# A change to a kernel

A Trainium2 kernel in raw Bass. Each change is traced through the code before it is run; then its result is given, and at the end why.

## The inputs

From the reference program:

~~~python
D_MODEL = 1024
BATCH = 1
SEQ = 128
DEPTH = 2
DEC_BATCH = 1
DEC_SEQ = 512
PAST_LEN = 256
GRID_W = 64
MIX_WIDTH = D_MODEL
ATT_WIDTH = MIX_WIDTH // 2
CONV_WIDTH = MIX_WIDTH - ATT_WIDTH
N_ATT_HEADS = 4
V_HEAD_DIM = ATT_WIDTH // N_ATT_HEADS
QK_HEAD_DIM = V_HEAD_DIM // 2
N_CONV_GROUPS = 8
CONV_K = 3
ROPE_BASE = 10000.0
D_FF = 2816
N_EXPERTS = 8
TOP_K = 2
D_FF_EXPERT = 1408
N_DENSE = (DEPTH + 1) // 2
N_MOE = DEPTH // 2
N_MOD = 6
Q_BLOCK = 128
NORM_EPS = 1e-6
IN_COLS = 3 * ATT_WIDTH + 3 * CONV_WIDTH
kernel_name = 'hybrid_diffattn_shortconv_prefix_dit_step'
_drawn_inputs = setup_inputs
def setup_inputs(seed: int = 0) -> dict:
    key = jax.random.key(seed)
    ks = jax.random.split(key, 21)
    f32 = jnp.float32
    def nrm(k, shape, s):
        return jax.random.normal(k, shape, f32) * s
    return {
        'x_prompt': nrm(ks[0], (BATCH, SEQ, D_MODEL), 1.0),
        'x_sample': nrm(ks[1], (DEC_BATCH, DEC_SEQ, D_MODEL), 1.0),
        'cache_k': nrm(ks[2], (DEC_BATCH, DEPTH, PAST_LEN, N_ATT_HEADS, 2, QK_HEAD_DIM), 1.0),
        'cache_v': nrm(ks[3], (DEC_BATCH, DEPTH, PAST_LEN, N_ATT_HEADS, V_HEAD_DIM), 1.0),
        'c': nrm(ks[4], (DEC_BATCH, D_MODEL), 1.0),
        'c_ctx': nrm(ks[5], (D_MODEL,), 1.0),
        'w_ada': nrm(ks[6], (DEPTH, D_MODEL, N_MOD * D_MODEL), 0.5 * D_MODEL ** -0.5),
        'b_ada': nrm(ks[7], (DEPTH, N_MOD * D_MODEL), 0.01),
        'norm_mix_g': 1.0 + nrm(ks[8], (DEPTH, D_MODEL), 0.02),
        'norm_ffn_g': 1.0 + nrm(ks[9], (DEPTH, D_MODEL), 0.02),
        'w_in': nrm(ks[10], (DEPTH, D_MODEL, IN_COLS), D_MODEL ** -0.5),
        'lambda_qk': nrm(ks[11], (DEPTH, 4, QK_HEAD_DIM), 0.1),
        'subln_g': 1.0 + nrm(ks[12], (DEPTH, V_HEAD_DIM), 0.02),
        'conv_w': nrm(ks[13], (DEPTH, CONV_K, CONV_WIDTH), CONV_K ** -0.5),
        'w_out': nrm(ks[14], (DEPTH, MIX_WIDTH, D_MODEL), MIX_WIDTH ** -0.5),
        'w_gu_dense': nrm(ks[15], (N_DENSE, D_MODEL, 2 * D_FF), D_MODEL ** -0.5),
        'w_down_dense': nrm(ks[16], (N_DENSE, D_FF, D_MODEL), D_FF ** -0.5),
        'w_router': nrm(ks[17], (N_MOE, D_MODEL, N_EXPERTS), D_MODEL ** -0.5),
        'w_gu_moe': nrm(ks[18], (N_MOE, N_EXPERTS, D_MODEL, 2 * D_FF_EXPERT), D_MODEL ** -0.5),
        'w_down_moe': nrm(ks[19], (N_MOE, N_EXPERTS, D_FF_EXPERT, D_MODEL), D_FF_EXPERT ** -0.5),
        'final_g': 1.0 + nrm(ks[20], (D_MODEL,), 0.02),
    }
def setup_inputs(seed=0):
    import zlib
    import numpy as np
    out = dict(_drawn_inputs(seed))
    spreads = {}
    factors = {'norm_mix_g': 2.804,
     'norm_ffn_g': 3.576,
     'subln_g': 24.885,
     'final_g': 8.812,
     'cache_k': 8.0,
     'cache_v': 8.0}
    for name, (base, spread) in spreads.items():
        noise = np.random.default_rng([zlib.crc32(name.encode()), seed]).standard_normal(out[name].shape)
        drawn = base * np.exp(spread * noise) if base else spread * noise
        out[name] = __import__('jax').numpy.asarray(drawn.astype(out[name].dtype))
    for name, factor in factors.items():
        out[name] = (out[name] * factor).astype(out[name].dtype)
    return out
~~~

## The kernel

This version passes the check below. Parts that the changes do not touch are left out, as marked.

~~~python
from contextlib import ExitStack
import concourse.bass as bass
from concourse import mybir
P = 128
D = 1024
KB = D // P
CTX, LAT, PAST = 128, 512, 256
T = CTX + LAT
HALF = T // 2
TT = T // P
NKEY = LAT + PAST
KCOLS = T + PAST
KT = KCOLS // P
LAYERS = 2
HEADS, QK, VH = 4, 64, 128
CONV_BLOCKS = 4
EXPERTS = 8
CAP = 256
ROUNDS = -(-T // CAP)
ST = CAP // P
FF = 1408
FB = FF // P
EPS = 1e-6
CHUNK = 8 * P
RAW, SPLIT = 6, 3
ADA_CH, IN_CH, OUT_CH, UNIT_CH = 48, 24, 8, 33
LAM_INIT = [0.8 - 0.6 * 2.718281828459045 ** (-0.3 * l) for l in range(LAYERS)]
SWAP = [(i + 16) % 32 for i in range(32)]
# ... lines 29 to 32 left out
ALU = mybir.AluOpType
ACT = mybir.ActivationFunctionType
AX = mybir.AxisListType.X
SEGMENTS = [(0, slice(0, CTX), slice(0, CTX), 0), (0, slice(CTX, HALF), slice(CTX, HALF), 1),
            (1, slice(0, HALF), slice(HALF, T), 1)]
TOKENS_OF = [(slice(0, CTX), 0), (slice(CTX, T), 1)]
def unit_groups():
    groups = []
    for c in range(2 * FB):
        groups.append((c, c, True, True, [(i, i) for i in range(KB)]))
    pieces = [(d, k) for d in range(KB) for k in range(FB)]
    for c in range(FB):
        part = [(i, *pieces[8 * c + i]) for i in range(8)]
        for d in sorted({p[1] for p in part}):
            mine = [(i, k) for i, dd, k in part if dd == d]
            groups.append((2 * FB + c, 2 * FB + d, mine[0][0] == 0, mine[-1][1] == FB - 1, mine))
    return groups
UNIT = unit_groups()
EXPERT = [("gather", i, i, None) for i in range(2)] + [("turn", i, 2 + i, None) for i in range(ST)] \
    + [("scatter", d, 4 + d, None) for d in range(KB)] + [("gu", c, 12 + c, c) for c in range(2 * FB)] \
    + [("down", k, 34, 2 * FB + k) for k in range(FB)]
EXPERT_BLOCKS = 36
EXPERT_OPERANDS = 2 + FB + ST
ADA_FIRST = [("rows", 0, k, k) for k in range(KB)] + [("rows", 1, 0, KB), ("turn", 0, 0, None)] \
    + [("rows", 1, k, KB + k) for k in range(1, KB - 1)] + [("norm", 0, 0, None)] \
    + [("rows", 1, KB - 1, 2 * KB - 1), ("spread", 0, 0, None), ("turn", 1, 0, None)]
ADA_BLOCK = {("rows", 0): 0, ("rows", 1): 1, ("turn", 0): 2, ("turn", 1): 3, ("norm", 0): 4, ("spread", 0): 4}
# ... lines 60 to 74 left out
DENSE = mingle([("unit", u, i) for u in range(2) for i in range(len(UNIT))], range(5, 9),
               lambda i: i > 0 and i % len(UNIT) < 2 * FB)
IN_KINDS = [("k", j) for j in range(4)] + [("q", j) for j in range(4)] + [("v", j) for j in range(4)] \
    + [("gc", j) for j in range(4)] + [("xin", j) for j in range(4)] + [("gb", j) for j in range(4)]
IN_SEQ = {l: [] for l in range(LAYERS)}
# ... lines 80 to 86 left out
def numbered(seq):
    out, c = [], 0
    for item in seq:
        has = item[1] == "rows" if item[0] == "ada" else item[0] == "unit" and UNIT[item[2]][2] \
            or item[0] not in ("turn", "unit")
        out.append((item, c if has else None))
        c += has
    return out, c
def blocks_of(seq):
    at, count, out = {}, 0, []
    for item in seq:
        key = item if item[0] == "ada" else (item[1], UNIT[item[2]][1])
        if key not in at:
            at[key] = count
            count += 1
        out.append(at[key])
    return out, count
IN_ITEMS = {l: numbered(IN_SEQ[l]) for l in range(LAYERS)}
DENSE_ITEMS = numbered(DENSE)
DENSE_BLOCKS = blocks_of(DENSE)
def plan():
    at, n, q, g = {}, 0, 0, 0
    for l in range(LAYERS):
# ... lines 110 to 115 left out
        else:
            steps += [("route", 0, 3 + TT, 3 + TT),
                      ("ffn", ROUNDS * EXPERTS * UNIT_CH, ROUNDS * EXPERTS * len(EXPERT),
                       ROUNDS * EXPERTS * EXPERT_BLOCKS),
                      ("last", 0, KB, KB)]
        for name, dn, dq, dg in steps:
            at[l, name] = (n, q, g)
            n, q, g = n + dn, q + dq, g + dg
    at["final"] = (n, q, g)
    return at
AT = plan()
NORM_AT = [(0, ADA_FIRST.index(("norm", 0, 0, None)), ADA_BLOCK["norm", 0]), AT[0, "norm2"], AT[1, "norm1"],
           AT[1, "norm2"], AT["final"]]
SPREAD_AT = [ADA_FIRST.index(("spread", 0, 0, None))] + [_at[1] + 1 for _at in NORM_AT[1:]]
STEPS = [(h, t, 0, CTX) if t == 0 else (h, t, CTX, NKEY) for h in range(HEADS) for t in range(TT)]
NS = len(STEPS)
def hybrid_step(nc, xT, condT, ada_w, in_w, out_w, gu_w, down_w, router_w, b_ada, g_mix, g_ffn, g_fin, lam_qk,
                subln, conv_w, kcT, vc, cos, sin, ident, iota, below, moe_down_w, y, newk, newv):
    with ExitStack() as ctx:
        def sb(name, shape, dt=F32, c=ctx):
            return c.enter_context(nc.sbuf_tensor(name, shape, dt))
        def sem(name):
            return ctx.enter_context(nc.semaphore(name))
        x = sb("x", [P, KB, T])
        a_hi = sb("a_hi", [P, KB, T], F32R)
        a_lo = sb("a_lo", [P, KB, T], F32R)
        raw = sb("raw", [P, RAW, CHUNK])
        w_hi = sb("w_hi", [P, SPLIT, CHUNK], F32R)
        w_lo = sb("w_lo", [P, SPLIT, CHUNK], F32R)
        st = sb("st", [P, 2, T])
        tt = sb("tt", [P, 2, T])
        sq = sb("sq", [P, 2, T])
# ... lines 148 to 153 left out
        ones = sb("ones", [P, P])
        idn = sb("idn", [P, P])
        cond = sb("cond", [P, KB, 2])
        cs = sb("cs", [P, KB, 2])
# ... lines 158 to 163 left out
        gfin = sb("gfin", [P, KB])
        lq = sb("lq", [P, LAYERS, 4 * QK])
        lp = sb("lp", [P, 2 * QK])
        lsum = sb("lsum", [P, 2])
        lexp = sb("lexp", [P, 2])
# ... lines 169 to 189 left out
        before = sb("before", [P, TT + 1, EXPERTS])
# ... lines 191 to 198 left out
            kT = sb("kT", [P, HEADS, KCOLS], c=mix)
            qT = sb("qT", [P, HEADS, T], c=mix)
# ... lines 201 to 203 left out
            pT = sb("pT", [P, 2, NKEY], c=mix)
            with ExitStack() as vs:
                vT = sb("vT", [P, HEADS, T], c=vs)
            pr = sb("pr", [P, 2, 2, NKEY], c=mix)
# ... lines 208 to 225 left out
        ps = ctx.enter_context(nc.psum_tensor("ps", [P, 4, 2, 512], F32))
        S = ps[:, 0:3].rearrange("p a b c -> p a (b c)")
        PT = ps[:, 3].rearrange("p b c -> p (b c)")[:, 0:NKEY]
        OT = ps[:, 3, 1, NKEY - 512:512].rearrange("p (a b) -> p a b", a=2)
# ... lines 230 to 253 left out
        ahi_done = sem("ahi_done")
        alo_done = sem("alo_done")
        kq_raw = sem("kq_raw")
        kq_ready = sem("kq_ready")
        vt_ready = sem("vt_ready")
        gcx_ready = sem("gcx_ready")
        conv_ready = sem("conv_ready")
        vtok_ready = sem("vtok_ready")
        row_done = sem("row_done")
        lam_sum = sem("lam_sum")
        lam_exp = sem("lam_exp")
        scores_done = sem("scores_done")
        max_done = sem("max_done")
        exp_done = sem("exp_done")
        comb_done = sem("comb_done")
        tr_done = sem("tr_done")
        pt_ready = sem("pt_ready")
        pv_done = sem("pv_done")
        att_ready = sem("att_ready")
        att_sq = sem("att_sq")
        att_root = sem("att_root")
        att_norm = sem("att_norm")
        silu_done = sem("silu_done")
        t_done = sem("t_done")
        dv_ready = sem("dv_ready")
        ev_ready = sem("ev_ready")
        lgT_ready = sem("lgT_ready")
        mask_ready = sem("mask_ready")
        most_ready = sem("most_ready")
        gates_set = sem("gates_set")
        gates_hi = sem("gates_hi")
        gates_ready = sem("gates_ready")
# ... lines 286 to 307 left out
        def _(sp):
            def load(n, src, it=0, per=0):
                if n >= RAW:
                    sp.wait_ge(lo_done, n - RAW + 1 + per * it)
                sp.dma_start(raw[:, n % RAW, :], src).then_inc(raw_full[n % RAW], 16)
            def load_cache(l):
                sp.dma_start(kT[:, :, T:KCOLS], kcT[l]).then_inc(cache_in[l], 16)
                sp.dma_start(vtok[:, TT:KT, :], vc[l]).then_inc(cache_in[l], 16)
            sp.dma_start(cond[:], condT).then_inc(cond_in, 16)
# ... lines 317 to 328 left out
            for l in range(LAYERS):
                w = 0
                for item, c in IN_ITEMS[l][0]:
                    if c == RAW:
# ... lines 333 to 335 left out
                        else:
                            sp.wait_ge(pv_done, l * NS)
                            sp.wait_ge(mm_done, AT[l, "norm1"][1])
                        load_cache(l)
# ... lines 340 to 348 left out
                sp.wait_ge(kq_raw, 8 * l + 4)
                sp.dma_start(newk[l], kT[:, :, 0:CTX]).then_inc(k_out, 16)
                sp.wait_ge(vt_ready, 4 * (l + 1))
                sp.dma_start(newv[l], vT[:, :, 0:CTX]).then_inc(v_out, 16)
# ... lines 353 to 363 left out
                    def experts(first):
                        with sp.Fori(0, EXPERTS // 2) as it:
                            for c in range(2, 2 * UNIT_CH + 2):
                                u, cc = c // UNIT_CH, c % UNIT_CH
                                e = 2 * it + u
                                src = gu_w[2 * FB * (2 + e) + cc] if cc < 2 * FB else moe_down_w[e, cc - 2 * FB]
                                load(n + c, src, first + it, 2 * UNIT_CH)
# ... lines 371 to 384 left out
        def _(pe):
            def open_block(g, it=0, per=0):
                if g >= 4:
                    pe.wait_ge(blk_free, g - 3 + per * it)
            def product(out, wsl, opnd_hi, opnd_lo, first, last):
                s, i = wsl
                whi = w_hi[:, s, i * P:(i + 1) * P]
                wlo = w_lo[:, s, i * P:(i + 1) * P]
                for w, o, f, e in ((whi, opnd_hi, first, False), (whi, opnd_lo, False, False),
                                   (wlo, opnd_hi, False, last)):
                    for hf in range(2):
                        ins = nc.tensor.matmul(out[:, hf, 0:HALF], w, o[:, hf * HALF:(hf + 1) * HALF],
                                               start=f, stop=e)
                return ins
            def project_out(l, opnd):
                n0, q0, g0 = AT[l, "out"]
                order = [4, 5, 6, 7, 0, 1, 2, 3]
                two_blocks([(n0, g0), (n0 + 1, g0 + 1)], opnd, order, HEADS, KB)
                for c in range(2, OUT_CH):
                    pe.wait_ge(lo_done, n0 + c + 1)
                    open_block(g0 + c)
                    for j, k in enumerate(order):
                        ins = product(ps[:, (g0 + c) % 4], ((n0 + c) % SPLIT, k), a_hi[:, k, :], a_lo[:, k, :],
                                      j == 0, j == KB - 1)
                    ins.then_inc(mm_done, 1)
            def sums_of(g, col, parts):
                for t in range(TT):
                    for squares in parts:
                        ins = nc.tensor.matmul(ps[:, g % 4, 0, col + t:col + t + 1], squares[:, t * P:(t + 1) * P],
                                               ones[:, 0:1], start=squares is parts[0], stop=squares is parts[-1])
                ins.then_inc(mm_done, 1)
            def spread(g, d):
                for hf in range(2):
                    ins = nc.tensor.matmul(ps[:, g % 4, hf, 0:HALF], ones[:], d[:, hf * HALF:(hf + 1) * HALF],
                                           start=True, stop=True)
                ins.then_inc(mm_done, 1)
            def norm_sums(i):
                n0, q0, g0 = NORM_AT[i]
                open_block(g0)
                pe.wait_ge(ss_add, KB * (i + 1))
                sums_of(g0, 0, [ss[:], sq[:, (KB - 1) % 2, :]])
            def norm_spread(i):
                pe.wait_ge(diag_ready, i + 1)
                spread(NORM_AT[i][2], diag[:].rearrange("p t c -> p (t c)"))
            def weigh_conditions(n, g, first, last):
                pe.wait_ge(lo_done, n + 1)
                k = first[1]
                for w in (w_hi, w_lo):
                    for hf in range(2):
                        ins = nc.tensor.matmul(ps[:, g % 4, hf, :], cs4[:, k, :],
                                               w[:, n % SPLIT, hf * 512:(hf + 1) * 512],
                                               start=(first[0] and w is w_hi), stop=(last and w is w_lo))
                ins.then_inc(mm_done, 1)
            def turn_rows(g, count):
                pe.wait_ge(row_done, count)
                open_block(g)
                for j in range(KB):
                    ins = nc.tensor.transpose(ps[:, g % 4, 0, 4 * j:4 * j + 4], mrow[0:4, j * P:(j + 1) * P],
                                              idn[0:4, 0:4])
                ins.then_inc(mm_done, 1)
            def two_blocks(blocks, opnd, order, j0=0, j1=KB):
                if j0 == 0:
                    for n, g in blocks:
                        pe.wait_ge(lo_done, n + 1)
                        open_block(g)
                for j in range(j0, j1):
                    k = order[j]
                    pe.wait_ge(alo_done, opnd + j + 1)
                    for n, g in blocks:
                        ins = product(ps[:, g % 4], (n % SPLIT, k), a_hi[:, k, :], a_lo[:, k, :], j == 0, j == KB - 1)
                        if j == KB - 1:
                            ins.then_inc(mm_done, 1)
            pe.wait_ge(ones_set, 1)
            for l in range(LAYERS):
# ... lines 459 to 477 left out
                for b, (item, c) in enumerate(IN_ITEMS[l][0]):
                    if b < 2:
                        continue
                    kind, j = item[0], item[1]
                    if kind == "ada":
                        if c is None:
                            turn_rows(g0 + b, item[2] + 1)
                        else:
                            open_block(g0 + b)
                            weigh_conditions(n0 + c, g0 + b, (True, item[3]), True)
                        continue
                    if kind != "turn":
                        pe.wait_ge(lo_done, n0 + c + 1)
                    open_block(g0 + b)
                    if kind == "turn":
                        pe.wait_ge(vt_ready, 4 * l + j + 1)
                        for t in range(TT):
                            ins = nc.tensor.transpose(ps[:, (g0 + b) % 4, t // 4, (t % 4) * P:(t % 4 + 1) * P],
                                                      vT[:, j, t * P:(t + 1) * P], idn[:])
                    else:
                        for k in range(KB):
                            ins = product(ps[:, (g0 + b) % 4], ((n0 + c) % SPLIT, k), a_hi[:, k, :], a_lo[:, k, :],
                                          k == 0, k == KB - 1)
                    ins.then_inc(mm_done, 1)
                if l == 0:
                    pe.wait_ge(late_in, 16 * 10)
                pe.wait_ge(blk_free, g0 + len(IN_SEQ[l]))
                pe.wait_ge(kq_ready, 8 * (l + 1))
                pe.wait_ge(cache_in[l], 32)
                pe.wait_ge(vtok_ready, 4 * (l + 1))
                def scores(m):
                    if m >= 2 * NS:
                        return
                    h, t, k0, nk = STEPS[m // 2]
                    s = m % 2
                    if m >= 3:
                        pe.wait_ge(exp_done, 2 * l * NS + m - 2)
                    for c0 in range(0, nk, 512):
                        c1 = min(nk, c0 + 512)
                        ins = nc.tensor.matmul(S[:, m % 3, c0:c1], qT[QK * s:QK * (s + 1), h, t * P:(t + 1) * P],
                                               kT[QK * s:QK * (s + 1), h, k0 + c0:k0 + c1],
                                               start=True, stop=True)
                    ins.then_inc(scores_done, 1)
                def weigh_values(i):
                    h, t, k0, nk = STEPS[i]
                    pe.wait_ge(pt_ready, l * NS + i + 1)
                    for j in range(nk // P):
                        ins = nc.tensor.matmul(OT[:, i % 2, :], vtok[:, k0 // P + j, h * VH:(h + 1) * VH],
                                               pT[:, i % 2, j * P:(j + 1) * P], start=(j == 0), stop=(j == nk // P - 1))
                    ins.then_inc(pv_done, 1)
                for m in range(3):
                    scores(m)
                for i, (h, t, k0, nk) in enumerate(STEPS):
                    scores(2 * i + 3)
                    if i > 0:
                        weigh_values(i - 1)
                    scores(2 * i + 4)
                    pe.wait_ge(comb_done, l * NS + i + 1)
                    if i > 0:
                        pe.wait_ge(att_ready, l * NS + i)
                    for j in range(nk // P):
                        ins = nc.tensor.transpose(PT[:, j * P:(j + 1) * P], pr[:, i % 2, 0, j * P:(j + 1) * P], idn[:])
                    ins.then_inc(tr_done, 1)
                weigh_values(NS - 1)
                n0, q0, g0 = AT[l, "sub"]
                pe.wait_ge(att_ready, (l + 1) * NS)
                pe.wait_ge(pt_ready, (l + 1) * NS)
                pe.wait_ge(exp_done, 2 * (l + 1) * NS)
                on0, oq0, og0 = AT[l, "out"]
                first = [(on0, og0), (on0 + 1, og0 + 1)]
                order = [4, 5, 6, 7, 0, 1, 2, 3]
                for h in range(HEADS):
                    pe.wait_ge(att_sq, HEADS * l + h + 1)
                    sums_of(g0, TT * h, [sq[:, h % 2, :]])
                    if h % 2:
                        two_blocks(first, operand[l, "cat"], order, h - 1, h + 1)
                for h in range(HEADS):
                    pe.wait_ge(att_diag, HEADS * l + h + 1)
# ... lines 556 to 562 left out
                if l % 2 == 0:
                    two_blocks([(n0, g0), (n0 + 1, g0 + 1)], operand[l, "h2"], list(range(KB)))
                    for i, (item, c) in enumerate(DENSE_ITEMS[0]):
                        if i < 2:
                            continue
                        g = g0 + DENSE_BLOCKS[0][i]
                        if item[0] == "ada":
                            if c is None:
                                turn_rows(g, item[2] + 1)
                            else:
                                open_block(g)
                                weigh_conditions(n0 + c, g, (True, item[3]), True)
                            continue
                        u = item[1]
                        uc, b, new_chunk, end, pieces = UNIT[item[2]]
# ... lines 578 to 619 left out
                    def scatter(g, d, u, j=0, per=None):
                        for st_ in range(ST):
                            for part in (ey_hi, ey_lo):
                                for hf in range(2):
                                    ins = nc.tensor.matmul(ps[:, g % 4, hf, 0:HALF], part[:, st_, d * P:(d + 1) * P],
                                                           selT[:, u, st_, hf * HALF:(hf + 1) * HALF],
                                                           start=(st_ == 0 and part is ey_hi),
                                                           stop=(st_ == ST - 1 and part is ey_lo))
                        ins.then_inc(mm_done, 1)
# ... lines 629 to 686 left out
                    def experts(first):
                        with pe.Fori(0, EXPERTS // 2) as it:
                            for u in range(2):
                                expert(u, it, first + it)
# ... lines 691 to 708 left out
        def _(act):
            def split_hi(n, q, it=0, pern=0, perq=0):
                s = n % SPLIT
                act.wait_ge(raw_full[n % RAW], 16 * (n // RAW + 1) + 16 * (pern // RAW) * it)
                if q > 0:
                    act.wait_ge(mm_done, q + perq * it)
                nc.scalar.activation(w_hi[:, s, :], raw[:, n % RAW, :], ACT.Copy).then_inc(hi_done, 1)
            def square(i, kb, dst_sem=sq_done):
                m = KB * i + kb
                if i == 0:
                    act.wait_ge(x_in[kb], 16)
                else:
                    act.wait_ge(x_new, KB * (i - 1) + kb + 1)
                if m >= 2:
                    act.wait_ge(ss_add, m - 1)
                nc.scalar.activation(sq[:, m % 2, :], x[:, kb, :], ACT.Square).then_inc(dst_sem, 1)
            def root(i, width):
                n0, q0, g0 = NORM_AT[i]
                act.wait_ge(mm_done, q0 + 1)
                nc.scalar.activation(rms[:, 0, :], ps[:, g0 % 4, 0, 0:TT], ACT.Sqrt,
                                     bias=eps[:, 0:1], scale=1.0 / width).then_inc(root_done, 1)
            def modulate(i, opnd):
                l, which = i // 2, i % 2
                act.wait_ge(mod_ready, 2 * l + which + 1)
                for kb in range(KB):
# ... lines 734 to 744 left out
                    act.wait_ge(h_done, KB * i + kb + 1)
                    nc.scalar.activation(a_hi[:, kb, :], tt[:, kb % 2, :], ACT.Copy).then_inc(ahi_done, 1)
            def take_rows(grp, g0):
                nc.scalar.activation(mrow[0:4, :].rearrange("p (a b) -> p a b", a=2),
                                     ps[0:4, (g0 + ADA_BLOCK["rows", grp]) % 4, :, :], ACT.Copy).then_inc(row_done, 1)
            split_hi(0, 0)
            split_hi(1, 0)
            act.wait_ge(cond_in, 16)
            nc.scalar.activation(cs[:], cond[:], ACT.Silu).then_inc(silu_c, 1)
            act.wait_ge(silu_c, 1)
            nc.scalar.activation(cs4[:, :, 0:2], cs[:], ACT.Copy).then_inc(cs_hi, 1)
            for l in range(LAYERS):
                if l == 0:
# ... lines 758 to 775 left out
                for b, (item, c) in enumerate(IN_ITEMS[l][0]):
# ... lines 777 to 780 left out
                    if kind in ("k", "q", "v", "gc"):
                        act.wait_ge(mm_done, q0 + b + 1)
                        buf = {"k": kT, "q": qT, "v": vT, "gc": gcx}[kind]
                        if kind == "v" and j == 0 and l:
                            act.wait_ge(tr_done, l * NS)
                        if kind == "k" and j == 0 and l:
                            act.wait_ge(k_out, 16 * l)
                        nc.scalar.activation(buf[:, j, 0:T].rearrange("p (a b) -> p a b", a=2), src, ACT.Copy,
                                             scale=QK ** -0.5 if kind == "q" else 1.0)\
                            .then_inc({"k": kq_raw, "q": kq_raw, "v": vt_ready, "gc": gcx_ready}[kind], 1)
                act.wait_ge(lam_sum, l + 1)
# ... lines 792 to 794 left out
                def exponentials(m):
                    i, s = m // 2, m % 2
                    nk = STEPS[i][3]
                    act.wait_ge(max_done, 2 * l * NS + m + 1)
                    if i >= 2:
                        act.wait_ge(tr_done, l * NS + i - 1)
                    nc.scalar.activation(pr[:, i % 2, s, 0:nk], S[:, m % 3, 0:nk], ACT.Exp,
                                         bias=nbias[:, m % 4:m % 4 + 1], accum_out=rsum[:, i % 2, s:s + 1])\
                        .then_inc(exp_done, 1)
                def take_output(i):
                    h, t, _, _ = STEPS[i]
                    act.wait_ge(pv_done, l * NS + i + 1)
                    nc.scalar.activation(att[:, h, t * P:(t + 1) * P], OT[:, i % 2, :], ACT.Copy).then_inc(att_ready, 1)
                def take_transposed(i):
                    nk = STEPS[i][3]
                    act.wait_ge(tr_done, l * NS + i + 1)
                    if i >= 2:
                        act.wait_ge(pv_done, l * NS + i - 1)
                    nc.scalar.activation(pT[:, i % 2, 0:nk], PT[:, 0:nk], ACT.Copy).then_inc(pt_ready, 1)
                for i in range(NS):
                    exponentials(2 * i)
                    if i >= 1:
                        take_transposed(i - 1)
                    exponentials(2 * i + 1)
                    if i >= 1:
                        take_output(i - 1)
                    if i % 5 == 0:
                        j = i // 5
                        act.wait_ge(conv_ready, 4 * l + j + 1)
                        nc.scalar.activation(a_hi[:, 4 + j, :], gcx[:, j, :], ACT.Copy).then_inc(ahi_done, 1)
                def square_head(h):
                    act.wait_ge(att_ready, l * NS + (h + 1) * TT)
                    if h >= 2:
                        act.wait_ge(mm_done, AT[l, "sub"][1] + h - 1)
                    nc.scalar.activation(sq[:, h % 2, :], att[:, h, :], ACT.Square).then_inc(att_sq, 1)
                for h in range(2):
                    square_head(h)
                take_transposed(NS - 1)
                take_output(NS - 1)
                n0, q0, g0 = AT[l, "sub"]
                for h in range(2, HEADS):
                    square_head(h)
                act.wait_ge(mm_done, q0 + HEADS)
                nc.scalar.activation(rms[:].rearrange("p h t -> p (h t)"), ps[:, g0 % 4, 0, 0:HEADS * TT], ACT.Sqrt,
                                     bias=eps[:, 0:1], scale=1.0 / VH).then_inc(att_root, 1)
                for h in range(HEADS):
                    act.wait_ge(att_norm, HEADS * l + h + 1)
                    nc.scalar.activation(a_hi[:, h, :], att[:, h, :], ACT.Copy).then_inc(ahi_done, 1)
                n0, q0, g0 = AT[l, "out"]
                for c in range(OUT_CH):
                    split_hi(n0 + c + 2, q0 + c)
                    square(2 * l + 1, c)
                root(2 * l + 1, D)
                modulate(2 * l + 1, operand[l, "h2"])
                n0, q0, g0 = AT[l, "ffn"]
                if l % 2 == 0:
                    for i, (item, c) in enumerate(DENSE_ITEMS[0]):
                        if c is not None:
                            split_hi(n0 + c + 2, q0 + i)
                        if item[0] == "ada":
                            continue
                        u = item[1]
                        _, b, _, end, _ = UNIT[item[2]]
                        if not end:
                            continue
                        f, ff = b // 2, u * FB + b // 2
                        if b >= 2 * FB:
# ... lines 862 to 870 left out
                        else:
                            act.wait_ge(t_done, ff + 1)
                            nc.scalar.activation(act_hi[:, f, :], tt[:, f % 2, :], ACT.Copy).then_inc(ahi_done, 1)
                else:
                    rn, rq, rg = AT[l, "route"]
                    act.wait_ge(mm_done, rq + 1)
                    nc.scalar.activation(lgT[:].rearrange("p (a b) -> p a b", a=2), ps[0:EXPERTS, rg % 4, :, 0:HALF],
                                         ACT.Copy).then_inc(lgT_ready, 1)
                    for b in (1, 3):
                        act.wait_ge(mm_done, rq + b + 1)
                        nc.scalar.activation(ht_hi[:, 0 if b == 1 else 1, :].rearrange("p (a b) -> p a b", a=2),
                                             ps[:, (rg + b) % 4], ACT.Copy).then_inc(ahi_done, 1)
                    act.wait_ge(dv_ready, 1)
                    nc.scalar.activation(ev[:], dv[:], ACT.Exp).then_inc(ev_ready, 1)
                    for b in range(4, 2 + TT):
                        act.wait_ge(mm_done, rq + b + 1)
                        nc.scalar.activation(ht_hi[:, b - 2, :].rearrange("p (a b) -> p a b", a=2),
                                             ps[:, (rg + b) % 4], ACT.Copy).then_inc(ahi_done, 1)
                    act.wait_ge(gates_set, 1)
                    nc.scalar.activation(grouped[:, :, :, 0], gates[:], ACT.Copy).then_inc(gates_hi, 1)
                    def expert(u, it, now):
                        nn, qq, gg = n0 + u * UNIT_CH, q0 + u * len(EXPERT), g0 + u * EXPERT_BLOCKS
                        pern, perq = 2 * UNIT_CH, 2 * len(EXPERT)
                        ff = FC0 + u * FB
                        for j, (kind, i, b, c) in enumerate(EXPERT):
# ... lines 896 to 898 left out
                            if kind == "gather":
                                act.wait_ge(mm_done, qq + j + 1 + perq * now)
                                nc.scalar.activation(hg_hi[:, 4 * i:4 * i + 4, :].rearrange("p (a k) c -> p a (k c)", a=2),
                                                     ps[:, slot], ACT.Copy).then_inc(ahi_done, 1)
                            elif kind == "turn":
                                act.wait_ge(mm_done, qq + j + 1 + perq * now)
# ... lines 905 to 914 left out
                            elif kind == "gu":
                                f = i // 2
                                act.wait_ge(t_done, ff + f + 1 + 2 * FB * now)
                                nc.scalar.activation(ea_hi[:, f, :], tt[:, f % 2, 0:CAP], ACT.Copy).then_inc(ahi_done, 1)
                            elif kind == "down" and i == FB - 1:
                                act.wait_ge(mm_done, qq + j + 1 + perq * now)
# ... lines 921 to 925 left out
                    def experts(first):
                        with act.Fori(0, EXPERTS // 2) as it:
                            for u in range(2):
                                expert(u, it, first + it)
# ... lines 930 to 962 left out
        def _(dve):
            chain = [0]
            def link(ins):
                chain[0] += 1
                ins.then_inc(dve_step, 1)
                dve.wait_ge(dve_step, chain[0])
            def split_lo(n, it=0, pern=0):
                s = n % SPLIT
                dve.wait_ge(hi_done, n + 1 + pern * it)
                nc.vector.tensor_tensor(w_lo[:, s, :], raw[:, n % RAW, :], w_hi[:, s, :].bitcast(F32), ALU.subtract)\
                    .then_inc(lo_done, 1)
            def lo_part(dst, full, hi, done):
                dve.wait_ge(ahi_done, done)
                nc.vector.tensor_tensor(dst, full, hi.bitcast(F32), ALU.subtract).then_inc(alo_done, 1)
            def reciprocal_root(i):
                dve.wait_ge(root_done, i + 1)
                link(nc.vector.reciprocal(rms[:, 0, :], rms[:, 0, :]))
                diagonal(diag[:], 0).then_inc(diag_ready, 1)
            def diagonal(dst, h):
                return nc.vector.tensor_tensor(dst, idn[:].unsqueeze(1).broadcast_to([P, TT, P]),
                                               rms[:, h, :].unsqueeze(2).broadcast_to([P, TT, P]), ALU.mult)
            def halves(a):
                return a.rearrange("p (a b) -> p a b", a=2)
# ... lines 986 to 1002 left out
            def residual(l, g, gate, d, x_sem=None):
                for n, (hf, cols, toks, c) in enumerate(SEGMENTS):
                    ins = nc.vector.scalar_tensor_tensor(x[:, d, toks], ps[:, g % 4, hf, cols],
                                                         mods[:, l, gate * KB + d, c:c + 1], x[:, d, toks],
                                                         op0=ALU.mult, op1=ALU.add)
                ins.then_inc(blk_free, 1)
                if x_sem is not None:
                    dve.wait_ge(blk_free, g + 1)
                    dve.sem_inc(x_sem, 1)
# ... lines 1012 to 1039 left out
            def lambda_sums(l):
                link(nc.vector.tensor_tensor(lp[:, 0:QK], lq[:, l, 0:QK], lq[:, l, QK:2 * QK], ALU.mult))
                link(nc.vector.tensor_tensor(lp[:, QK:], lq[:, l, 2 * QK:3 * QK], lq[:, l, 3 * QK:], ALU.mult))
                nc.vector.tensor_reduce(lsum[:], lp[:].rearrange("p (a b) -> p a b", a=2), AX, ALU.add)\
                    .then_inc(lam_sum, 1)
                link(nc.vector.tensor_scalar(subgs[:, l:l + 1], subg[:, l:l + 1], 1.0 - LAM_INIT[l], None,
                                             ALU.mult))
# ... lines 1047 to 1053 left out
            for l in range(LAYERS):
# ... lines 1055 to 1079 left out
                for b, (item, c) in enumerate(IN_ITEMS[l][0]):
# ... lines 1081 to 1098 left out
                    if kind in ("k", "q"):
                        buf = kT if kind == "k" else qT
                        kq = 8 * l + (0 if kind == "k" else 4) + j + 1
                        dve.wait_ge(kq_raw, kq)
# ... lines 1103 to 1124 left out
                                                                op0=ALU.mult, op1=ALU.add))
                            link(nc.vector.scalar_tensor_tensor(cv[:, lo:hi - 1], gcx[:, j, lo + 1:hi],
                                                                convw[:, l, 2, j:j + 1], cv[:, lo:hi - 1],
                                                                op0=ALU.mult, op1=ALU.add))
                        dve.wait_ge(mm_done, q0 + b + 1)
                        link(nc.vector.tensor_tensor(gcx[:, j, :].rearrange("p (a b) -> p a b", a=2),
                                                     cv.rearrange("p (a b) -> p a b", a=2), src, ALU.mult))
                        dve.sem_inc(blk_free, 1)
                        dve.sem_inc(conv_ready, 1)
                dve.wait_ge(lam_exp, l + 1)
                link(nc.vector.tensor_tensor(nlam[:], lexp[:, 1:2], lexp[:, 0:1], ALU.subtract))
                link(nc.vector.tensor_scalar(nlam[:], nlam[:], LAM_INIT[l], None, ALU.subtract))
                def row_max(m):
                    if m >= 2 * NS:
                        return
                    dve.wait_ge(scores_done, 2 * l * NS + m + 1)
                    nc.vector.tensor_reduce(nbias[:, m % 4:m % 4 + 1], S[:, m % 3, 0:STEPS[m // 2][3]], AX, ALU.max,
                                            negate=True).then_inc(max_done, 1)
                for m in range(3):
                    row_max(m)
                for i, (h, t, k0, nk) in enumerate(STEPS):
                    b = i % 2
                    dve.wait_ge(exp_done, 2 * (l * NS + i + 1))
                    link(nc.vector.reciprocal(rinv[:, b, :], rsum[:, b, :]))
                    link(nc.vector.tensor_scalar(pr[:, b, 1, 0:nk], pr[:, b, 1, 0:nk], rinv[:, b, 1:2], nlam[:, 0:1],
                                                 ALU.mult, ALU.mult))
                    nc.vector.scalar_tensor_tensor(pr[:, b, 0, 0:nk], pr[:, b, 0, 0:nk], rinv[:, b, 0:1],
                                                   pr[:, b, 1, 0:nk], op0=ALU.mult, op1=ALU.add)\
                        .then_inc(comb_done, 1)
                    row_max(2 * i + 3)
                    row_max(2 * i + 4)
# ... lines 1156 to 1162 left out
                for h in range(-2, HEADS):
# ... lines 1164 to 1170 left out
                    if h < 0:
                        continue
                    if h:
                        lo_part(a_lo[:, h - 1, :], att[:, h - 1, :], a_hi[:, h - 1, :], operand[l, "cat"] + 4 + h)
# ... lines 1175 to 1215 left out
                else:
                    rn, rq, rg = AT[l, "route"]
                    def token_lo(b):
                        t = 0 if b == 1 else b - 2
                        dve.wait_ge(ahi_done, operand[l, "h2"] + t + 1)
                        nc.vector.tensor_tensor(ht_lo[:, t, :].rearrange("p (a b) -> p a b", a=2), ps[:, (rg + b) % 4],
                                                ht_hi[:, t, :].bitcast(F32).rearrange("p (a b) -> p a b", a=2),
                                                ALU.subtract).then_inc(alo_done, 1)
                        dve.wait_ge(alo_done, operand[l, "h2"] + t + 1)
                        dve.sem_inc(blk_free, 1)
# ... lines 1226 to 1272 left out
                    def selection(e, count):
                        nc.vector.tensor_copy(rcol[:], rank[:, :, e]).then_inc(rcol_set, 1)
                        dve.wait_ge(rcol_set, count + 1)
                        for t in range(TT):
                            ins = nc.vector.tensor_scalar(sel[:, t, :], iot[:], rcol[:, t:t + 1], None, ALU.is_equal)
                        ins.then_inc(sel_ready, 1)
                    def expert(u, it, now):
# ... lines 1280 to 1283 left out
                        for j, (kind, i, b, c) in enumerate(EXPERT):
# ... lines 1285 to 1321 left out
                            elif kind == "down" and i == FB - 1:
                                for st_ in range(ST):
                                    done = oo + 2 + FB + st_ + 1 + pero * now
                                    dve.wait_ge(ahi_done, done)
                                    for hf in range(2):
                                        cols = slice(512 * hf, 512 * (hf + 1))
# ... lines 1328 to 1331 left out
                                    ins.then_inc(alo_done, 1)
                                    dve.wait_ge(alo_done, done)
                                    dve.sem_inc(blk_free, 1)
                    def experts(first):
                        with dve.Fori(0, EXPERTS // 2) as it:
                            for u in range(2):
                                expert(u, it, first + it)
# ... lines 1339 to 1364 left out
def kernel(**inputs):
# ... lines 1366 to 1368 left out
    def arr(a):
        return np.ascontiguousarray(a)
    def cols(w):
        *lead, k, n = w.shape
        w = w.reshape(*lead, k // P, P, n // P, P)
        r = len(lead)
        return arr(w.transpose(*range(r), r + 2, r + 1, r, r + 3)).reshape(*lead, n // P, P, k)
    I = {k: np.asarray(v) for k, v in inputs.items()}
# ... lines 1377 to 1395 left out
    def feat(a):
        a = a.reshape(*a.shape[:-1], -1, P)
        return arr(np.moveaxis(a, -1, 0))
# ... lines 1399 to 1420 left out
    args = [nc.dram_tensor(n, a.shape, mybir.dt.from_np(a.dtype), kind="ExternalInput").ap()
            for n, a in arrays.items()]
    outs = [("y", (P, KB, T)), ("newk", (LAYERS, P, HEADS, CTX)), ("newv", (LAYERS, P, HEADS, CTX))]
    args += [nc.dram_tensor(n, s, F32, kind="ExternalOutput").ap() for n, s in outs]
# ... lines 1425 to 1431 left out
~~~

## The check

Each version is built for the chip and then run in the instruction-level simulator with its race detector on. The run must end, and the outputs must be finite and agree with the reference within bounds. A version can fail by a data race, a semaphore race, a deadlock, NaN or inf, wrong values, a read of memory that it has not written, or a refusal by the build. The simulator fills memory that was never written with NaN and refuses most reads of bytes that still belong to an earlier tile. The race detector takes semaphore waits and drains, with what follows from them, as order. Queue order serves between TensorE's matmuls and transposes, except in the row-tile case below; on another engine it does not order a compute instruction's write after an earlier compute instruction's read, whatever the distance. It also counts as data races, when nothing orders them, two engines on one PSUM bank and 32-partition quadrant, reads included; two matmuls from different row tiles of one tiling mode into one bank and quadrant; and two Pool instructions in which different Q7 cores both read or both write the same 16 partitions, the cores being counted from each operand's start partition. A wait on an engine's compute instruction covers its earlier compute instructions. Most reads of SBUF or PSUM bytes last written under another tensor's name are refused, padding included.

## Change 1, to the kernel above

~~~diff
--- before.py
+++ after.py
@@ -129,6 +129,9 @@
 SPREAD_AT = [ADA_FIRST.index(("spread", 0, 0, None))] + [_at[1] + 1 for _at in NORM_AT[1:]]
 STEPS = [(h, t, 0, CTX) if t == 0 else (h, t, CTX, NKEY) for h in range(HEADS) for t in range(TT)]
 NS = len(STEPS)
+def tails(i):
+    return sum(nk > 512 for _, _, _, nk in STEPS[:i + 1])
+TAILS = tails(NS - 1)
 def hybrid_step(nc, xT, condT, ada_w, in_w, out_w, gu_w, down_w, router_w, b_ada, g_mix, g_ffn, g_fin, lam_qk,
                 subln, conv_w, kcT, vc, cos, sin, ident, iota, below, moe_down_w, y, newk, newv):
     with ExitStack() as ctx:
@@ -266,7 +269,10 @@
         max_done = sem("max_done")
         exp_done = sem("exp_done")
         comb_done = sem("comb_done")
+        scores_even = sem("scores_even")
         tr_done = sem("tr_done")
+        tr_tail = sem("tr_tail")
+        pt_tail = sem("pt_tail")
         pt_ready = sem("pt_ready")
         pv_done = sem("pv_done")
         att_ready = sem("att_ready")
@@ -505,19 +511,22 @@
                 pe.wait_ge(kq_ready, 8 * (l + 1))
                 pe.wait_ge(cache_in[l], 32)
                 pe.wait_ge(vtok_ready, 4 * (l + 1))
-                def scores(m):
-                    if m >= 2 * NS:
-                        return
-                    h, t, k0, nk = STEPS[m // 2]
-                    s = m % 2
-                    if m >= 3:
-                        pe.wait_ge(exp_done, 2 * l * NS + m - 2)
-                    for c0 in range(0, nk, 512):
-                        c1 = min(nk, c0 + 512)
-                        ins = nc.tensor.matmul(S[:, m % 3, c0:c1], qT[QK * s:QK * (s + 1), h, t * P:(t + 1) * P],
-                                               kT[QK * s:QK * (s + 1), h, k0 + c0:k0 + c1],
-                                               start=True, stop=True)
-                    ins.then_inc(scores_done, 1)
+                def scores(*ms):
+                    todo = []
+                    for m in ms:
+                        if m >= 2 * NS:
+                            continue
+                        if m >= 3:
+                            pe.wait_ge(exp_done, 2 * l * NS + m - 2)
+                        nk = STEPS[m // 2][3]
+                        todo += [(c0, m, min(nk, c0 + 512), min(nk, c0 + 512) == nk) for c0 in range(0, nk, 512)]
+                    for c0, m, c1, last in sorted(todo):
+                        h, t, k0, nk = STEPS[m // 2]
+                        rows = slice(QK * (m % 2), QK * (m % 2 + 1))
+                        ins = nc.tensor.matmul(S[:, m % 3, c0:c1], qT[rows, h, t * P:(t + 1) * P],
+                                               kT[rows, h, k0 + c0:k0 + c1], start=True, stop=True)
+                        if last:
+                            ins.then_inc(scores_done if m % 2 else scores_even, 1)
                 def weigh_values(i):
                     h, t, k0, nk = STEPS[i]
                     pe.wait_ge(pt_ready, l * NS + i + 1)
@@ -525,19 +534,26 @@
                         ins = nc.tensor.matmul(OT[:, i % 2, :], vtok[:, k0 // P + j, h * VH:(h + 1) * VH],
                                                pT[:, i % 2, j * P:(j + 1) * P], start=(j == 0), stop=(j == nk // P - 1))
                     ins.then_inc(pv_done, 1)
-                for m in range(3):
-                    scores(m)
+                def turn_weights(i, j0, j1, done):
+                    for j in range(j0, j1):
+                        ins = nc.tensor.transpose(PT[:, j * P:(j + 1) * P], pr[:, i % 2, 0, j * P:(j + 1) * P], idn[:])
+                    ins.then_inc(done, 1)
+                scores(0, 1)
+                scores(2)
                 for i, (h, t, k0, nk) in enumerate(STEPS):
-                    scores(2 * i + 3)
-                    if i > 0:
-                        weigh_values(i - 1)
-                    scores(2 * i + 4)
+                    scores(2 * i + 3, 2 * i + 4)
                     pe.wait_ge(comb_done, l * NS + i + 1)
                     if i > 0:
-                        pe.wait_ge(att_ready, l * NS + i)
-                    for j in range(nk // P):
-                        ins = nc.tensor.transpose(PT[:, j * P:(j + 1) * P], pr[:, i % 2, 0, j * P:(j + 1) * P], idn[:])
-                    ins.then_inc(tr_done, 1)
+                        pe.wait_ge(pt_ready, l * NS + i)
+                    if i > 1:
+                        pe.wait_ge(att_ready, l * NS + i - 1)
+                    if nk > 512:
+                        turn_weights(i, 4, nk // P, tr_tail)
+                    turn_weights(i, 0, min(4, nk // P), tr_done)
+                    if i > 0:
+                        if nk > 512:
+                            pe.wait_ge(pt_tail, TAILS * l + tails(i))
+                        weigh_values(i - 1)
                 weigh_values(NS - 1)
                 n0, q0, g0 = AT[l, "sub"]
                 pe.wait_ge(att_ready, (l + 1) * NS)
@@ -807,17 +823,21 @@
                     nc.scalar.activation(att[:, h, t * P:(t + 1) * P], OT[:, i % 2, :], ACT.Copy).then_inc(att_ready, 1)
                 def take_transposed(i):
                     nk = STEPS[i][3]
-                    act.wait_ge(tr_done, l * NS + i + 1)
                     if i >= 2:
                         act.wait_ge(pv_done, l * NS + i - 1)
-                    nc.scalar.activation(pT[:, i % 2, 0:nk], PT[:, 0:nk], ACT.Copy).then_inc(pt_ready, 1)
+                    if nk > 512:
+                        act.wait_ge(tr_tail, TAILS * l + tails(i))
+                        nc.scalar.activation(pT[:, i % 2, 512:nk], PT[:, 512:nk], ACT.Copy).then_inc(pt_tail, 1)
+                    act.wait_ge(tr_done, l * NS + i + 1)
+                    nc.scalar.activation(pT[:, i % 2, 0:min(nk, 512)], PT[:, 0:min(nk, 512)], ACT.Copy)\
+                        .then_inc(pt_ready, 1)
                 for i in range(NS):
                     exponentials(2 * i)
                     if i >= 1:
                         take_transposed(i - 1)
                     exponentials(2 * i + 1)
-                    if i >= 1:
-                        take_output(i - 1)
+                    if i >= 2:
+                        take_output(i - 2)
                     if i % 5 == 0:
                         j = i // 5
                         act.wait_ge(conv_ready, 4 * l + j + 1)
@@ -830,6 +850,7 @@
                 for h in range(2):
                     square_head(h)
                 take_transposed(NS - 1)
+                take_output(NS - 2)
                 take_output(NS - 1)
                 n0, q0, g0 = AT[l, "sub"]
                 for h in range(2, HEADS):
@@ -1137,7 +1158,7 @@
                 def row_max(m):
                     if m >= 2 * NS:
                         return
-                    dve.wait_ge(scores_done, 2 * l * NS + m + 1)
+                    dve.wait_ge(scores_done if m % 2 else scores_even, l * NS + m // 2 + 1)
                     nc.vector.tensor_reduce(nbias[:, m % 4:m % 4 + 1], S[:, m % 3, 0:STEPS[m // 2][3]], AX, ALU.max,
                                             negate=True).then_inc(max_done, 1)
                 for m in range(3):
~~~

### Trace

1. Hunks in order.
 - `tails(i)` and `TAILS`: a host-side count of steps with `nk > 512`.
 - Semaphores `scores_even`, `tr_tail` and `pt_tail` are added.
 - `scores(*ms)`: takes several products, waits for all of them first, then issues them sorted by `c0`. Odd m counts on `scores_done`, even m on `scores_even`. Touches S.
 - PE step loop: transposes are split into tail (`tr_tail`) and head (`tr_done`). `weigh_values(i - 1)` moves to the end of the trip. The `att_ready` wait drops from `l * NS + i` to `l * NS + i - 1`, and a `pt_ready` wait is added.
 - ACT `take_transposed`: two copies, tail then head.
 - ACT loop: `take_output(i - 2)` replaces `take_output(i - 1)`. After the loop, `take_output(NS - 2)` is added.
 - DVE `row_max`: waits on the parity semaphore.

2. Banks. `ps` is [P, 4, 2, 512] fp32, so each [a, b] pair is one 2 KiB bank. S slots 0, 1, 2 are banks 0-1, 2-3, 4-5. PT is columns 0:768 of pair 3: 0:512 is bank 6, and 512:768 is columns 0:256 of bank 7. OT starts at `NKEY - 512` = 256 in bank 7 and holds two 128-column slots. The PT tail and both OT slots therefore share bank 7, across all 128 partitions.

3. Constants. HEADS * TT = 20, so NS = 20. Steps with t = 0 (0, 5, 10, 15) have nk = 128; the other 16 have nk = 768. TAILS = 16. tails(0) = 0, tails(1) = 1, tails(19) = 16. Each step with nk = 768 adds one to `tr_tail` and one to `pt_tail`, so `TAILS * l + tails(i)` is the exact cumulative count in both layers.

4. Do the paired scores conflict across row tiles? Odd m uses rows 64:128 and even m rows 0:64, so these are different row tiles. `scores(3, 4)` writes slots 0 and 1, which are different banks. Slot 0 goes from m = 0 to m = 3, across parities, but `pe.wait_ge(exp_done, 2 * l * NS + m - 2)` at m = 3 needs count 1, which is exp(0), and exp(0) itself follows the completed product. m = 4 needs 2, exp(1). Within a semaphore every increment comes from one parity, at most one product to each `scores` call, and PE's matmuls complete in order, so each count is ordered. `row_max(m)` waits for m//2 + 1: m = 0 needs even 1, m = 1 odd 1, m = 39 odd 20. Each parity gets 20 per layer, matching `l * NS`. Closed.

5. Does pairing deadlock? PE trip i first needs exp_done 2i+2, which is exp(2i+1). That is ACT trip i, after take_transposed(i-1), whose transposes PE issued in trip i-1. exp(2i+1) needs row_max(2i+1), whose scores PE issued in trip i-1; DVE runs it in its own trip i-1. At i = 0, exp(1) needs only `scores(0, 1)`. Then `comb_done` i+1 follows from exp_done 2i+2. Closed so far.

6. Rest of trip i. `pt_ready` i comes from take_transposed(i-1) in ACT trip i, before exp(2i+1). `att_ready` i-1 comes from take_output(i-2) in ACT trip i, needing pv_done i-1, i.e. weigh_values(i-2) at the end of PE trip i-1. `pt_tail` tails(i) comes from take_transposed(i) in ACT trip i+1, which needs exp(2i+2): its scores were issued in PE trip i-1. It also needs pv_done i-1, already met. At i = 19 the copy is the one after the ACT loop, behind `square_head(0)` and `(1)`, which need att_ready 5 and 10; both are reached in the loop. No cycle appears in the printed lines.

7. SBUF reuse. exp writes `pr[:, i % 2]` after tr_done i-1, which is the head of step i-2. Its tail was issued earlier on PE, and matmuls complete in order there, so the wait covers both. take_transposed(i) writes `pT[:, i % 2]` after pv_done i-1, i.e. weigh_values(i-2), the last reader of that slot. weigh_values(i-1) waits `pt_ready` i; the tail copy precedes the head copy on ACT, so that wait covers the tail too. Closed.

8. Bank 6. Head transposes of step i follow `pt_ready` i, the finished head copy of step i-1. The head copy of step i follows `tr_done` i+1. Closed.

9. Bank 7 in a middle trip, i = 7. PE tail transposes wait `pt_ready` 7 (take_transposed(6) done) and `att_ready` 6 (take_output(5) done). ACT's next bank 7 reads are tail copy 7, held by `tr_tail`, and take_output(6), held by pv_done 7. weigh_values(6) then waits `pt_tail` tails(7) = 6, so the tail copy has finished. take_output(6) follows pv_done 7, and trip 8 waits `att_ready` 7 before touching bank 7. For i = 5 (nk = 128) there is no tail; weigh_values(4) is still behind `att_ready` 4, which is take_output(3), and take_output(4) waits for it. Closed inside the loop.

10. Bank 7 after the loop. In trip 19 PE waits `att_ready` l*20 + 18, which covers take_output(17), the output taken in ACT's last trip. It issues tail and head, waits `pt_tail`, and runs weigh_values(18), giving pv_done 19. The next line is `weigh_values(NS - 1)`, whose only wait is `pe.wait_ge(pt_ready, l * NS + i + 1)`, i.e. 20. It writes `OT[:, 1, :]` in bank 7.

11. ACT at the same place: `take_transposed(NS - 1)`, `take_output(NS - 2)`, `take_output(NS - 1)`. take_transposed(19) raises pt_ready to 20. take_output(18) comes after it in program order, waits pv_done 19 (weigh_values(18)), and reads `OT[:, 0, :]` in bank 7. Is it ordered against weigh_values(19)? Neither direction holds. PE needs only pt_ready 20, incremented before take_output(18) on ACT, and a wait covers only earlier instructions. ACT needs pv_done 19, not 20. `pe.wait_ge(att_ready, (l + 1) * NS)` stands after weigh_values(19). The old loop's wait on `l * NS + i` at i = 19 covered take_output(18), and the lowered wait no longer does. The suspicion stands.

12. Do the disjoint OT slots save it? Slot 0 is columns 256:384 and slot 1 columns 384:512, both in bank 7 on partitions 0-127. The Trainium skill's PSUM page says a TensorE write and a ScalarE read on one bank and quadrant collide whether they touch the same bytes or disjoint columns. So this is a bank conflict, starting in layer 0. Both sides can be released at about the same moment.

13. Remaining places. take_output(19) waits pv_done 20 and is ordered. `sums_of` follows `att_ready` (l+1)*NS. The new ACT and PE operands are fp32 PSUM slices within one bank or one slot, legal for those engines. Left-out DVE lines in the step loop cannot add the missing order between the PE and ACT lines quoted, which are printed in full.

14. Weighing. Counts, parity semaphores, slots and liveness all close. One fault remains: at the end of each layer's attention, weigh_values(19) writes bank 7 while take_output(18) reads it, with no wait between them. It depends on no input and is met first in layer 0. The forecast is a data race through a PSUM bank conflict.

Verdict before the run: it fails with a data race (chance of passing: 4 in 100).

### Result

The version failed with a data race.

~~~text
PsumBankConflict: PSUM bank conflict (core 0): Activation READ(ps) and the earlier PE WRITE(ps) both use PSUM bank 7, partitions 0-31, and nothing orders them: the earlier instruction is PE instruction #1656 and engine Activation is only synchronized with PE instructions through #1650.
Prior Instruction I-3790 :  PE Matmult out=[dt.float32@ps_set+3968:[[4096, 128], [1, 128]]] in=[dt.float32@pT_set+1408:[[1536, 128], [1, 128]], dt.float32@vtok_set+3456:[[3584, 128], [1, 128]]] start_tensor_calc=False stop_tensor_calc=True tile_size=(128, 128) tile_position=(0, 0)  update:S[pv_done]++1
Current Instruction I-15319 : ACT Activation wait:S[pv_done]>=19 out=[dt.float32@att_set+2304:[[2560, 128], [1, 128]]] in=[dt.float32@ps_set+3840:[[4096, 128], [1, 128]], 0, 1, 0] func=ActivationFunctionType.Copy  update:S[att_ready]++1
~~~

## Trying a fix

Steps 10 to 12 found it: pv_done>=19 belongs to take_output(18), reading slot 0 at ps+3840; PE #1656 ends weigh_values(19), writing slot 1 at ps+3968. Activation's order stops at #1650. PE must wait for att_ready l * NS + 19 before weigh_values(NS - 1).

~~~diff
--- before.py
+++ after.py
@@ -555,4 +555,5 @@
                             pe.wait_ge(pt_tail, TAILS * l + tails(i))
                         weigh_values(i - 1)
+                pe.wait_ge(att_ready, (l + 1) * NS - 1)
                 weigh_values(NS - 1)
                 n0, q0, g0 = AT[l, "sub"]
~~~

The new wait needs att_ready 19 in layer 0 and 39 in layer 1, raised by take_output(18) after its bank 7 read. That output needs pv_done 19 or 39, already issued by weigh_values(18), and stands behind take_transposed(NS - 1), which needs tr_tail and tr_done from trip 19, issued before the new wait too, so no cycle forms. The next att_ready increment waits for weigh_values(19), so the count is exact. The remaining risk is a later fault hidden by the first, in left-out lines; the printed counts close in both layers. Chance of passing: 93 in 100.

The patched version passed the check.

The patched version passed, though it was not run on a chip; this confirms the missing wait as the only fault that the check met. It cures the race: the wait on `att_ready` stands before `weigh_values(NS - 1)` in both layers. It gives up only the overlap of that product with `take_output(18)`, which was the fault. Paired scores, split transposes and the new counts stay. No other printed place needs the same mending.

## Why change 1 failed

The deciding rule is that two engines may not use one PSUM bank and quadrant unordered, reads included and at disjoint columns. By the Trainium skill's PSUM page an actual overlap raises `PSUM_COLLISION` and readers mostly get wrong data. A chip is therefore exposed to harm. Before the change, `pe.wait_ge(att_ready, l * NS + i)` in the last trip held these lines apart.

The trace in hindsight. The forecast was right, by the right cause: steps 10 to 12 named the pair, the bank and the lowered wait. Step 5 is false at the end of the loop: "PE trip i first needs exp_done 2i+2" does not hold for i = 18 in layer 0, where m = 40 is skipped and m = 39 needs 37, nor for i = 19, where no scores remain. Its finding of no deadlock stands. The patched version leaves the paired scores, split transposes and new counts in place and passes, which settles those doubts for the simulator. Step 13 set aside left-out DVE lines; the result bears it out.

To carry over. When a software pipeline's drain wait is loosened by one trip, check the calls after the loop as well: an output product may write the PSUM bank from which another engine still copies the previous slot, even at disjoint columns.
